# A change to a kernel

A Trainium2 kernel in Tile. Each change is traced through the code before it is run; then its result is given, and at the end why.

## The inputs

From the reference program:

~~~python
D_MODEL = 2048
BATCH = 1
SEQ = 512
DEPTH = 1
A_HEADS = 8
A_KV_HEADS = 2
A_HEAD_DIM = 128
IDX_HEADS = 16
IDX_DIM = 64
TOPK_MAX = 256
M_HEADS = 8
M_Q_LORA = 512
M_KV_LORA = 256
M_NOPE = 128
M_ROPE = 64
M_V = 128
D_FF = 5632
CONV_W = 3
ROPE_THETA = 500000.0
ROT_FRACTION = 4
EPS = 1e-6
Q_BLOCK = 128
N_ADA = 6
IN_SIZES = (A_HEADS * A_HEAD_DIM, A_KV_HEADS * A_HEAD_DIM, A_KV_HEADS * A_HEAD_DIM,
            IDX_HEADS * IDX_DIM, IDX_DIM, IDX_HEADS,
            M_Q_LORA, M_KV_LORA, M_ROPE,
            D_MODEL, D_MODEL)
IN_DIM = sum(IN_SIZES)
IDX_W_SCALE = (IDX_HEADS * IDX_DIM) ** -0.5
kernel_name = 'hybrid_dsa_mla_convffn_adaln'
_drawn_inputs = setup_inputs
def setup_inputs(seed: int = 0) -> dict:
    key = jax.random.key(seed)
    ks = jax.random.split(key, 24)
    f32 = jnp.float32
    def nrm(k, shape, scale):
        return jax.random.normal(k, shape, f32) * scale
    def gain(k, shape):
        return 1.0 + 0.02 * jax.random.normal(k, shape, f32)
    L, D = DEPTH, D_MODEL
    x = nrm(ks[0], (BATCH, SEQ, D), 1.0)
    c = nrm(ks[1], (BATCH, D), 1.0)
    offset = jax.random.randint(ks[2], (BATCH, 1), 0, 1024, dtype=jnp.int32)
    positions = (jnp.arange(SEQ, dtype=jnp.int32)[None, :] + offset).astype(jnp.int32)
    return {
        'x': x,
        'c': c,
        'positions': positions,
        'g_attn': gain(ks[3], (L, D)),
        'g_ffn': gain(ks[4], (L, D)),
        'w_ada': nrm(ks[5], (L, D, N_ADA * D), 0.5 * D ** -0.5),
        'b_ada': nrm(ks[6], (L, N_ADA * D), 0.01),
        'w_in': nrm(ks[7], (L, D, IN_DIM), D ** -0.5),
        'g_qa': gain(ks[8], (L, A_HEAD_DIM)),
        'g_ka': gain(ks[9], (L, A_HEAD_DIM)),
        'g_mq_lat': gain(ks[10], (L, M_Q_LORA)),
        'w_mq_up': nrm(ks[11], (L, M_Q_LORA, M_HEADS * (M_NOPE + M_ROPE)), M_Q_LORA ** -0.5),
        'g_mkv_lat': gain(ks[12], (L, M_KV_LORA)),
        'w_mkv_up': nrm(ks[13], (L, M_KV_LORA, M_HEADS * (M_NOPE + M_V)), M_KV_LORA ** -0.5),
        'g_qm': gain(ks[14], (L, M_NOPE + M_ROPE)),
        'g_km': gain(ks[15], (L, M_NOPE + M_ROPE)),
        'w_pa': nrm(ks[16], (L, A_HEADS * A_HEAD_DIM, D), (A_HEADS * A_HEAD_DIM) ** -0.5),
        'w_pb': nrm(ks[17], (L, M_HEADS * M_V, D), (M_HEADS * M_V) ** -0.5),
        'w_o': nrm(ks[18], (L, D, D), D ** -0.5),
        'w_up': nrm(ks[19], (L, D, 2 * D_FF), D ** -0.5),
        'w_conv': nrm(ks[20], (L, CONV_W, 2 * D_FF), CONV_W ** -0.5),
        'b_conv': nrm(ks[21], (L, 2 * D_FF), 0.01),
        'w_down': nrm(ks[22], (L, D_FF, D), D_FF ** -0.5),
    }
def setup_inputs(seed=0):
    import zlib
    import numpy as np
    out = dict(_drawn_inputs(seed))
    spreads = {}
    factors = {'g_attn': 8.0,
     'g_ffn': 8.0,
     'b_ada': 6.117,
     'g_qa': 8.0,
     'g_ka': 8.0,
     'g_mq_lat': 8.0,
     'w_mq_up': 2.819,
     'g_mkv_lat': 8.0,
     'g_qm': 8.0,
     'g_km': 8.0,
     'b_conv': 33.7}
    for name, (base, spread) in spreads.items():
        noise = np.random.default_rng([zlib.crc32(name.encode()), seed]).standard_normal(out[name].shape)
        drawn = base * np.exp(spread * noise) if base else spread * noise
        out[name] = jnp.asarray(drawn.astype(out[name].dtype))
    for name, factor in factors.items():
        out[name] = (out[name] * factor).astype(out[name].dtype)
    return out
~~~

## The kernel

This version passes the check below. Parts that the changes do not touch are left out, as marked.

~~~python
import math
from collections import deque
from contextlib import ExitStack, nullcontext
import concourse.bass as bass
import concourse.tile as tile
from concourse import mybir
from concourse.masks import make_identity
from concourse._compat import with_exitstack
F32 = mybir.dt.float32
F32R = mybir.dt.float32r
BF = mybir.dt.bfloat16
I32 = mybir.dt.int32
AF = mybir.ActivationFunctionType
ALU = mybir.AluOpType
AX = mybir.AxisListType
P = 128
T = 512
D = 2048
KD = D // P
EPS = 1e-6
NEG = -1e30
THETA = 500000.0
C_QA, C_KA, C_QI, C_KI = 0, 1024, 1536, 2560
C_MQ, C_MKV, C_GA, C_GB = 2640, 3152, 3472, 5520
DFF = 5632
@with_exitstack
def trunk_layer_kernel(
    ctx: ExitStack,
    tc: tile.TileContext,
    x, c, positions, g_attn, g_ffn, w_ada, b_ada, w_in, w_gs, g_qa, g_ka, g_mq_lat, w_mq_up,
    g_mkv_lat, w_mkv_up, g_qm, g_km, w_pa, w_pb, w_o, w_up, w_ups, w_conv, b_conv, w_downs,
    out,
    n_slots=81,
    PRI=4000,
    GP=3,
    U1=4,
    U2=10,
    PLAN="A0 A1|A2 A3|B0 B1 B2 B3|A4 A5 A6 A7|B4 B5 B6 B7|A8 A9 A10 A11|B8 B9 B10 B11|A12 A13 A14 A15 B12 B13 B14 B15",
    TS=0.36,
    TP=1.25,
    TB=1.25,
    TO=1.25,
    HG=2,
    AFT=(-1,),
    HPRI=400,
    PEU=((2, 5, 8, 11, 14),) + ((),) * 7,
    WU=(50, 20),
    DH=(5, 6, 6, 5),
    LATE=(36, 44),
    HOLD=21,
):
    nc = tc.nc
    V, A, G, PE, SP = nc.vector, nc.scalar, nc.gpsimd, nc.tensor, nc.sync
    pool = ctx.enter_context(tc.tile_pool(name="main", bufs=1))
    sm = ctx.enter_context(tc.tile_pool(name="small", bufs=6))
    psum = ctx.enter_context(tc.tile_pool(name="psum", bufs=1, space=bass.MemoryType.PSUM))
    dram = ctx.enter_context(tc.tile_pool(name="scratch", bufs=1, space=bass.MemoryType.DRAM))
    cur = [None] * n_slots
    free = deque(range(n_slots))
    held = {}
    clock = [0]
    rested = [0] * n_slots
    def get(dt=F32):
        i = min(free, key=lambda n: rested[n])
        free.remove(i)
        if cur[i] is None or cur[i].dtype != dt:
            cur[i] = pool.tile([P, T], dt, name=f"slot{i}", tag=f"slot{i}")
        held[id(cur[i])] = i
        return cur[i]
    def getr():
        return get(F32R)
    def put(*ts, lag=2):
        for t in ts:
            i = held.pop(id(t))
            rested[i] = clock[0] + lag
            free.append(i)
    bank = [psum.tile([P, T], F32, name=f"bank{i}") for i in range(8)]
    WR, WS = 5 * 1104, 6 * 1104
    wraw = pool.tile([P, WR], F32, name="raw")
    whl = pool.tile([P, WS], F32R, name="whl")
    hi_b, lo_b, rawq, raw_at = [], [], deque(), []
    cnt = {"wt": 0, "half": 0, "at": 0}
    def weight_bufs(nr, nh, w):
        assert nr * w <= WR and 2 * nh * w <= WS and len(rawq) == len(raw_at)
        age = [[i for i, t in enumerate(rawq) if t is b[0]][0] for b in raw_at]
        def freed(x):
            return max([a for a, (_, lo, hi) in zip(age, raw_at) if lo < x + w and x < hi], default=0)
        raw_at[:] = [(wraw[:, i * w:(i + 1) * w], i * w, (i + 1) * w) for i in sorted(range(nr), key=lambda i: freed(i * w))]
        rawq.clear()
        rawq.extend(b[0] for b in raw_at)
        hi_b[:] = [whl[:, 2 * i * w:(2 * i + 1) * w] for i in range(nh)]
        lo_b[:] = [whl[:, (2 * i + 1) * w:(2 * i + 2) * w] for i in range(nh)]
        cnt["wt"] = 0
    weight_bufs(5, 3, 1104)
    def r32(ap):
        return ap.bitcast(F32)
    def wtile(src, k0, kg, c0, n, pri=PRI, more=None, behind=None):
        i = cnt["wt"] % len(hi_b)
        cnt["wt"] += 1
        raw = rawq.popleft()
        w = kg * n
        if more:
            w += more[1]
        hi, lo = hi_b[i][:, :w], lo_b[i][:, :w]
        with tc.high_priority(offset=pri):
            SP.dma_start(raw[:, :kg * n].rearrange("p (k n) -> p k n", k=kg),
                         src[k0 * P:(k0 + kg) * P, c0:c0 + n].rearrange("(k p) n -> p k n", p=P))
            if more:
                SP.dma_start(raw[:, n:w], src[k0 * P:(k0 + 1) * P, more[0]:more[0] + more[1]])
            with tc.issue_after(behind.ins) if behind else nullcontext():
                A.activation(hi, raw[:, :w], AF.Copy)
                V.tensor_tensor(lo, raw[:, :w], r32(hi), ALU.subtract)
        rawq.append(raw)
        if more:
            return hi, lo
        return (hi.rearrange("p (k n) -> p k n", k=kg), lo.rearrange("p (k n) -> p k n", k=kg))
    def split(dst_hi, dst_lo, src):
        A.activation(dst_hi, src, AF.Copy)
        V.tensor_tensor(dst_lo, src, r32(dst_hi), ALU.subtract)
    def mm3(o, lh, ll, rh, rl, first, last):
        PE.matmul(o, lh, rh, start=first, stop=False)
        PE.matmul(o, lh, rl, start=False, stop=False)
        PE.matmul(o, ll, rh, start=False, stop=last)
    def lin_fm(*a, tick=None, **k):
        for _ in lin_steps(*a, **k):
            if tick:
                tick()
    def lin_steps(src, c0, act, K, banks, evac, M=4):
        kn = 8 // M
        for kg in range(0, K, kn):
            wh, wl = wtile(src, kg, kn, c0, M * P)
            for m in range(M):
                ms = slice(m * P, (m + 1) * P)
                for i in range(kn):
                    k = kg + i
                    ah, al = act[k]
                    mm3(banks[m], wh[:, i, ms], wl[:, i, ms], ah, al, k == 0, k == K - 1)
                if kg + kn == K:
                    evac(m, banks[m])
            yield None
    def lin_tm(src, c0, n, act, K, banks, evac, k0=0, tick=None):
        for kg in range(0, K, 2):
            wh, wl = wtile(src, k0 + kg, 2, c0, n)
            for tb in range(4):
                ts = slice(tb * P, (tb + 1) * P)
                for i in range(2):
# ... lines 147 to 154 left out
    def half():
        cnt["half"] += 1
        return bank[4:8] if cnt["half"] % 2 == 0 else bank[0:4]
    ident = pool.tile([P, P], F32, name="ident")
    make_identity(nc, ident)
    ones = pool.tile([P, 1], F32, name="ones")
    V.memset(ones, 1.0)
    ones_r = pool.tile([P, P], F32R, name="ones_r")
    A.activation(ones_r, ones.to_broadcast([P, P]), AF.Copy)
    mhalf = pool.tile([P, 4], F32, name="mhalf")
    G.memset(mhalf, -0.5)
    def load_x():
        xs = [[get() for cs in range(4)] for tb in range(4)]
        for tb in range(4):
            for cs in range(4):
                SP.dma_start(xs[tb][cs], x[tb * P:(tb + 1) * P, cs * 512:(cs + 1) * 512])
        return xs
    def rows(ap):
        return ap.rearrange("o (j p) -> (o j) p", p=P)
# ... lines 174 to 189 left out
    def late_loads():
        SP.dma_start(posi, rows(positions))
        for j in range(3):
            SP.dma_start(v2[0:88, j * P:(j + 1) * P], rows(w_conv[j:j + 1, :]))
        SP.dma_start(v2[0:88, 3 * P:4 * P], rows(b_conv))
        SP.dma_start(grow[:, 0:32], g_qa[:, 0:32].to_broadcast([P, 32]))
        SP.dma_start(grow[:, 32:64], g_ka[:, 0:32].to_broadcast([P, 32]))
        SP.dma_start(grow[:, 64:128], g_qm[:, P:192].to_broadcast([P, 64]))
        SP.dma_start(grow[:, 128:192], g_km[:, P:192].to_broadcast([P, 64]))
    col1 = pool.tile([P, P], F32, name="col1")
    col2 = pool.tile([P, 26], F32, name="col2")
    c_act = pool.tile([P, KD], F32, name="c_act")
# ... lines 202 to 204 left out
    Z = zslot[:, 0:256].bitcast(BF)
    G.memset(Z, 0.0)
    G.affine_select(out=Z[:, 384:512], in_=Z[:, 384:512], compare_op=ALU.is_ge, fill=NEG,
                    base=0, pattern=[[-1, P]], channel_multiplier=1)
    def rsqrt_mean(dst, ss, n, w):
        v = sm.tile([P, w], F32, name="rsm")
        V.tensor_scalar(v, ss, 1.0 / n, EPS, op0=ALU.mult, op1=ALU.add)
        G.tensor_tensor(dst, v, mhalf[:, :w], ALU.pow)
    def keep_warm(n):
        for _ in range(n):
            PE.matmul(bank[6][:, 0:P], r32(ones_r), r32(ones_r), start=True, stop=True)
    keep_warm(WU[0])
    ssx = pool.tile([P, 16], F32, name="ssx")
    rstd = pool.tile([P, 4], F32, name="rstd")
    junk, junk2 = get(), get()
    for tb in range(4):
# ... lines 221 to 226 left out
        ssr = sm.tile([P, 1], F32, name="ss1")
        V.tensor_reduce(ssr, ssx[:, tb * 4:tb * 4 + 4], axis=AX.X, op=ALU.add)
        rsqrt_mean(rstd[:, tb:tb + 1], ssr, D, 1)
        for q in range(4):
            if tb > 1 and q % 2:
                A.activation(xs[tb][q], xs[tb][q], AF.Copy, scale=rstd[:, tb:tb + 1])
            else:
                V.tensor_scalar(xs[tb][q], xs[tb][q], rstd[:, tb:tb + 1], None, op0=ALU.mult)
    put(junk, junk2)
    def bcast_rows(cols, b):
        t = get()
        for tb in range(4):
            PE.matmul(b[:, tb * P:(tb + 1) * P], cols[:, tb:tb + 1].to_broadcast([P, P]), ident,
                      start=True, stop=True)
        V.tensor_copy(t, b)
        return t
# ... lines 243 to 249 left out
    for ks in (range(0, 7), range(7, 14), range(14, KD)):
# ... lines 251 to 254 left out
        for k in ks:
            t = get()
            A.activation(t, bank[k % 7], AF.Copy)
            xT.append(t)
    for r in xs:
        put(*r)
    mod = pool.tile([P, 96], F32, name="mod")
    s_a = pool.tile([P, KD], F32, name="s_a")
    s_f = pool.tile([P, KD], F32, name="s_f")
    def mod_cols(dst, ps, bcol):
        V.tensor_tensor(dst, ps, bcol, ALU.add)
# ... lines 266 to 271 left out
    def ada_units(g, ks):
        acc = accs[g % 2]
        for k in ks:
# ... lines 275 to 279 left out
            if on_pe:
                for q in range(4):
                    PE.matmul(bank[7][:, g * 4 + q:g * 4 + q + 1], raw[:, q * P:(q + 1) * P],
                              c_act[:, k:k + 1], start=g == 0 and k == PEU[0][0] and q == 0,
                              stop=False, skip_group_check=True)
            else:
                with tc.issue_after(cols0[g - 1].ins) if g in (1, 2) else nullcontext():
                    if k == 0:
                        V.tensor_scalar(acc, raw, c_act[:, k:k + 1], None, op0=ALU.mult)
# ... lines 289 to 292 left out
    def ada_sum(g):
        for q in range(4):
            PE.matmul(bank[7][:, g * 4 + q:g * 4 + q + 1], accs[g % 2][:, q * P:(q + 1) * P], ones,
                      start=False, stop=q == 3, skip_group_check=True)
    def ada_cols(g):
        mb = bank[7][:, g * 4:g * 4 + 4]
        mod_cols(mod[:, 2 * g:2 * g + 2], mb[:, 0:2], col1[:, 2 * g:2 * g + 2])
        mod_cols(mod[:, 16 + 2 * g:18 + 2 * g], mb[:, 2:4], col1[:, 16 + 2 * g:18 + 2 * g])
        cols0.append(V.scalar_tensor_tensor(s_a[:, 2 * g:2 * g + 2], mod[:, 16 + 2 * g:18 + 2 * g], 1.0,
                                            col1[:, 96 + 2 * g:98 + 2 * g], op0=ALU.add, op1=ALU.mult))
    part = {"A": [None] * 7, "B": [None] * 7}
    def quarter_k(j, w):
        name, k = items[j]
        wh, wl = w
        hh, hl = h[k]
        first = j == 0 or items[j - 1][0] != name
        last = j + 1 == len(items) or items[j + 1][0] != name
        if first:
            seg0[0] = k
        seg = seg0[0]
        def fin(i, b, r=P):
            if last:
                if not seg:
                    part[name][i] = get()
                t = part[name][i][0:r]
                if seg:
                    V.tensor_tensor(t, t, b, ALU.add)
                elif i % 2:
                    V.tensor_copy(t, b)
                else:
                    A.activation(t, b, AF.Copy)
# ... lines 324 to 346 left out
    seg0 = [0]
    def prefetch(i, behind=None):
        if i < len(items) and i not in ws:
            name, k = items[i]
            if name == "A":
                hi, lo = wtile(w_in, k, 1, C_QI, 1104, pri=0, behind=behind)
                ws[i] = hi[:, 0], lo[:, 0]
            else:
                ws[i] = wtile(w_in, k, 1, C_KA, 512, pri=0, more=(C_GA, 384))
    def mod_tiles(g):
        with tc.high_priority(offset=HPRI) if g < 2 else nullcontext():
            ada_cols(g)
            for k in (2 * g, 2 * g + 1):
                hi, lo, t = getr(), getr(), ht[k % 2]
                A.activation(t, xT[k], AF.Identity, bias=mod[:, k:k + 1], scale=s_a[:, k:k + 1])
                A.activation(hi, t, AF.Copy)
                last_h[0] = V.tensor_tensor(lo, t, r32(hi), ALU.subtract)
                h.append((hi, lo))
                put(xT[k])
# ... lines 366 to 401 left out
    wcv = pool.tile([P, 4, 88], F32, name="wcv")
# ... lines 403 to 409 left out
    pos_c = pool.tile([P, 4], F32, name="pos_c")
    V.tensor_copy(pos_c, bank[7][:, 256:260])
    NF = 56
# ... lines 413 to 423 left out
    MAGIC = 12582912.0
    TWO_PI = 2.0 * math.pi
# ... lines 426 to 428 left out
    V.tensor_scalar(nn, nn, MAGIC, None, op0=ALU.add)
# ... lines 430 to 432 left out
    PIC = 3.1415925
# ... lines 434 to 464 left out
    def rope(t3, H, rot, name, tb):
        h = rot // 2
        tmp = sm.tile([P, 2, H, rot], F32, name="ropetmp", bufs=2)
        a, b = tmp[:, 0], tmp[:, 1]
        cr = tabs[name][:, tb, 0, :]
        sr = tabs[name][:, tb, 1, :]
        V.tensor_tensor(a, t3[:, :, 0:rot], cr[:, None, :].to_broadcast([P, H, rot]), ALU.mult)
        V.tensor_tensor(b[:, :, 0:h], t3[:, :, h:rot], sr[:, None, 0:h].to_broadcast([P, H, h]), ALU.mult)
        V.tensor_tensor(b[:, :, h:rot], t3[:, :, 0:h], sr[:, None, h:rot].to_broadcast([P, H, h]), ALU.mult)
        V.tensor_tensor(t3[:, :, 0:rot], a, b, ALU.add)
    AT = bank[4:8]
    MM = bank[0:4]
    def at_bank():
        cnt["at"] += 1
        return AT[cnt["at"] % 4]
# ... lines 480 to 482 left out
    wi = pool.tile([P, 4, 16], F32, name="wi")
# ... lines 484 to 502 left out
    for tb in range(1, 4):
        S = (tb + 1) * P
# ... lines 505 to 532 left out
        m8 = sm.tile([P, 8], F32, name="m8")
        wk = rl[0]
        src = acc
# ... lines 536 to 542 left out
        cgt = sm.tile([P, 1], F32, name="cgt")
        V.tensor_scalar(gt, acc[:, :S], thr, None, op0=ALU.is_gt)
        V.tensor_reduce(cgt, gt, axis=AX.X, op=ALU.add)
# ... lines 546 to 549 left out
        V.scalar_tensor_tensor(pre, pre, cgt, eq, op0=ALU.is_le, op1=ALU.mult)
# ... lines 551 to 558 left out
    def head_ss(dst, src3, i):
        n, d = src3.shape[1], src3.shape[2]
        t = sq[i % 2][:, :n * d].rearrange("p (n d) -> p n d", n=n)
        A.activation(t, src3, AF.Square)
        V.tensor_reduce(dst, t, axis=AX.X, op=ALU.add)
    nsc_a = pool.tile([P, 4, 8], F32, name="nsc_a")
# ... lines 565 to 567 left out
    for tb in range(4):
        t = kva[tb]
        k3 = t[:, 0:256].rearrange("p (n d) -> p n d", n=2)
        ss = sm.tile([P, 2], F32, name="ss2")
        head_ss(ss, k3, tb)
        r = sm.tile([P, 2], F32, name="rs2")
# ... lines 574 to 580 left out
        A.activation(kaT[g], b, AF.Copy, scale=gk_col)
    def ev_qa(cb):
        def ev(tb, b):
# ... lines 584 to 586 left out
            ss = sm.tile([P, 4], F32, name="ss4")
            head_ss(ss, q3, tb)
            n = nsc_a[:, tb, cb * 4:cb * 4 + 4]
            r = sm.tile([P, 4], F32, name="rs4")
# ... lines 591 to 604 left out
    def attend_bufs():
        att["p"] = [get() for _ in range(5)]
        att["t"] = [get() for _ in range(5)]
        att["o"] = [getr() for _ in range(4)]
    def attend_free(kinds="pto"):
        for k in kinds:
            put(*att[k])
    def quad(bufs, i):
        a, b = bufs[2 * i], bufs[2 * i + 1]
        return {3: a, 2: b[:, 128:512], 1: bufs[4][:, i * 256:(i + 1) * 256], 0: b[:, 0:128]}
    hcount = [0]
    def attend(*a):
        attend_pv(*attend_p(*a))
    def attend_p(qk, maskf, nsc, vf, dh, dl):
# ... lines 619 to 621 left out
        for qb in (3, 2, 1, 0):
            S = (qb + 1) * P
# ... lines 624 to 626 left out
            mn = sm.tile([P, 1], F32, name="mn")
            su = sm.tile([P, 1], F32, name="su")
            ri = sm.tile([P, 1], F32, name="ri")
# ... lines 630 to 654 left out
    oa_d = [(dram.tile([P, T], F32R, name=f"oah{i}"), dram.tile([P, T], F32R, name=f"oal{i}")) for i in range(8)]
    ob_d = [(dram.tile([P, T], F32R, name=f"obh{i}"), dram.tile([P, T], F32R, name=f"obl{i}")) for i in range(6)]
# ... lines 657 to 661 left out
    def ada_stream():
        for n, cb in enumerate(ada_blocks):
            assert len(pend) < 3
            acc = ada_acc[n % 3]
            for kp in range(8):
                if ada_in_slots[0]:
                    ts = [ada_ring.popleft(), ada_ring.popleft()] if ada_ring else [get(), get()]
                    for i in range(2):
                        k = kp * 2 + i
                        SP.dma_start(ts[i], w_ada[k * P:(k + 1) * P, cb * 512:(cb + 1) * 512])
                else:
                    raw = rawq.popleft()
                    t = raw[:, 0:1024].rearrange("p (k n) -> p k n", k=2)
                    SP.dma_start(t, w_ada[kp * 2 * P:(kp + 1) * 2 * P, cb * 512:(cb + 1) * 512]
# ... lines 676 to 684 left out
                if ada_ring_on[0]:
                    ada_ring.extend(ts)
                elif ada_in_slots[0]:
                    put(*ts)
                else:
                    rawq.append(raw)
                yield None
            pend.append((cb, acc))
            done[0] += 1
    pend = []
# ... lines 695 to 698 left out
    def ticker(rate, fb=None):
        def tick():
            credit[0] += rate
            while credit[0] >= 1.0:
                credit[0] -= 1.0
                next(stream, None)
                age[0] = age[0] + 1 if pend else 0
                if fb and age[0] > 3:
                    flush_cols(fb())
        return tick
    gtr_d = {cb: dram.tile([P, T], F32, name=f"gtr{cb}") for cb in (8, 9, 10, 11)}
    def flush_cols(b):
        while pend:
            cb, acc = pend.pop(0)
            hi, lo = getr(), getr()
            split(hi, lo, acc)
            PE.matmul(b, ones_r, hi, start=True, stop=False)
            PE.matmul(b, ones_r, lo, start=False, stop=True)
            put(hi, lo)
            if cb in gtr_d:
                A.activation(acc, b, AF.Copy)
                G.dma_start(gtr_d[cb], acc)
            else:
# ... lines 722 to 724 left out
                s4 = sm.tile([P, 4], F32, name="ss4")
                V.tensor_reduce(s4, a3, axis=AX.X, op=ALU.add)
                mod_cols(mod[:, cb * 4:cb * 4 + 4], s4, col1[:, cb * 4:cb * 4 + 4])
    def gate_row(t, cb):
        G.dma_start(t, gtr_d[cb])
        G.dma_start(t, b_ada[0:1, cb * 512:(cb + 1) * 512].to_broadcast([P, T]), accum_op=ALU.add)
    def reload(d):
        pairs = []
        for dh, dl in d:
            th, tl = getr(), getr()
            G.dma_start(th, dh)
            G.dma_start(tl, dl)
            pairs.append((th, tl))
        return pairs
    last = {}
    gate_d = [dram.tile([P, T], F32, name=f"gate{k}") for k in range(2 * KD)]
# ... lines 741 to 743 left out
    def ev_store(dst, j0):
        def ev(m, b):
            t = gst[m % 2]
            if m % 2:
                V.tensor_copy(t, b)
            else:
                A.activation(t, b, AF.Copy)
            last["store"] = G.dma_start(dst[j0 + m], t)
        return ev
    krot = pool.tile([P, 4, 64], F32, name="krot")
    ss_kr = pool.tile([P, 4], F32, name="ss_kr")
    kvT = [(getr(), getr()) for _ in range(2)]
    gmq, gmkv = col2[:, 16:20], col2[:, 20:22]
    def lat_rows(t, n, i):
        ss = sm.tile([P, 1], F32, name="ss1")
        A.activation(sq[i % 2][:, :n], t[:, :n], AF.Square, accum_out=ss)
        r = sm.tile([P, 1], F32, name="rs1")
        rsqrt_mean(r, ss, n, 1)
        V.tensor_scalar(t[:, :n], t[:, :n], r, None, op0=ALU.mult)
    def lat_T(ts, dst, gcol, k0=0):
        for k, (hi, lo) in enumerate(dst, k0):
            b = at_bank()
            for tb in range(4):
                PE.transpose(b[:, tb * P:(tb + 1) * P], ts[tb][:, k * P:(k + 1) * P], ident)
            A.activation(hi, b, AF.Copy, scale=gcol[:, k:k + 1])
            V.scalar_tensor_tensor(lo, b, gcol[:, k:k + 1], r32(hi), op0=ALU.mult, op1=ALU.subtract)
    ml = [get() for _ in range(4)]
    def ev_mkv(tb, b):
        t = ml[tb]
        A.activation(t[:, :320], b, AF.Copy)
        lat_rows(t, 256, tb)
        A.activation(sq[tb % 2][:, 0:64], t[:, 256:320], AF.Square, accum_out=ss_kr[:, tb:tb + 1])
        V.tensor_copy(krot[:, tb], t[:, 256:320])
        rope(krot[:, tb:tb + 1, :], 1, 64, "km", tb)
# ... lines 778 to 781 left out
    def ev_mq(tb, b):
        A.activation(ml2[tb], b, AF.Copy)
        lat_rows(ml2[tb], 512, tb)
    lin_tm(w_in, C_MQ, 512, h, KD, MM, ev_mq)
    mq_d = [(dram.tile([P, T], F32R, name=f"mqh{i}"), dram.tile([P, T], F32R, name=f"mql{i}")) for i in range(4)]
    for k, (dh, dl) in enumerate(mq_d):
        hi, lo = getr(), getr()
# ... lines 789 to 793 left out
    def gate_steps():
        for n in list(range(GP)) + [7]:
            j0 = 3 + n * 4
            yield from lin_steps(w_in, C_GA + j0 * P, h, KD, MM, ev_store(gate_d, j0), M=1 if n == 7 else 4)
    gates = gate_steps()
    tick = ticker(1, at_bank)
    def fill(n, ticks=0):
        for _ in range(n):
            if next(gates, 0) == 0:
                break
            for _ in range(ticks):
                tick()
    attend_bufs()
    ada_in_slots[0] = True
    prev = None
    for hd in range(9):
        if hd < 8:
            g = hd // 4
            def qk(o, qb, S, hd=hd, g=g):
                PE.matmul(o[:, :S], qaT[qb, g][:, (hd % 4) * P:(hd % 4 + 1) * P], kaT[g][:, :S], start=True, stop=True)
            state = attend_p(qk, lambda qb: mask[qb], lambda qb, hd=hd: nsc_a[:, qb, hd:hd + 1],
                             lambda kc, g=g: kva[kc][:, 256 + g * P:256 + (g + 1) * P], *oa_d[hd])
        fill(1, 1)
        if prev:
# ... lines 818 to 827 left out
    HT = T // 2
    KH = KD // 2
    WN = KH * P
    def sums(ts, n):
        return [tuple(x[:, (k % 2) * HT:(k % 2 + 1) * HT] for x in ts[n][k // 2]) for k in range(KH)]
    def quarter(act, k0, c0):
        return [(act[k0 + k][0][:, c0:c0 + HT], act[k0 + k][1][:, c0:c0 + HT]) for k in range(KH)]
    def operands(act, ts):
        return (quarter(act, 0, 0), quarter(act, KH, 0), quarter(act, KH, HT)) + tuple(sums(ts, n) for n in range(4))
    def sum_tiles(raw, ts):
        for n in range(4):
            hi, lo = getr(), getr()
            split(hi, lo, raw[n])
            ts[n].append((hi, lo))
            put(raw[n])
    class Pair:
        def __init__(self, rs, load, fin, K=KH, scale=None):
            self.rs, self.load, self.fin, self.K, self.scale = rs, load, fin, K, scale
    def seven(work, pairs_of_banks, hook=None, AHEAD=2, ring=None):
        def pair_steps(n, p):
            bx, by = pairs_of_banks[n % len(pairs_of_banks)]
            X, Y, Z = bx[:, :HT], by[:, :HT], by[:, HT:]
            L, E = {}, {}
            W = p.K * P
            g1, g2 = p.scale or (None, None)
            r11, r21, r22, t1, t2, t3, t4 = p.rs
            def done(t):
                rawq.append(t)
            def load(blk):
                t = rawq.popleft()
                SP.dma_start(t[:, :W], p.load(blk))
                return t
            def hilo(t):
                i = cnt["wt"] % len(hi_b)
                cnt["wt"] += 1
                hi, lo = hi_b[i][:, :W], lo_b[i][:, :W]
                split(hi, lo, t[:, :W])
                return hi, lo
            def comb(o, a, b, op):
                V.tensor_tensor(o[:, :W], a[:, :W], b[:, :W], op)
            def copy(o, b, g):
                if g is not None:
                    A.activation(o, b, AF.Copy, scale=g)
                else:
                    A.activation(o, b, AF.Copy)
            def plus(o, b, g):
                if g is not None:
                    V.scalar_tensor_tensor(o, b, g, o, op0=ALU.mult, op1=ALU.add)
                else:
                    V.tensor_tensor(o, b, o, ALU.add)
            def p1():
                L[11] = load(0)
                L[21] = load(1)
                return hilo(L[11])
            def p7():
                s3 = rawq.pop()
                comb(s3, L[21], L[11], ALU.subtract)
                r = hilo(s3)
                done(s3)
                L[22] = load(3)
                return r
            def p6():
                comb(L[21], L[21], L[22], ALU.add)
                comb(L[11], L[21], L[11], ALU.subtract)
                r = hilo(L[11])
                L[12] = load(2)
                return r
            def p2():
                return hilo(L[12])
            def p5():
                r = hilo(L[21])
                comb(L[12], L[12], L[11], ALU.subtract)
                done(L[11])
                done(L[21])
                return r
            def p4():
                r = hilo(L[22])
                done(L[22])
                return r
            def p3():
                r = hilo(L[12])
                done(L[12])
                return r
            def e1():
                E["u1"] = ring.popleft() if ring else get()
                copy(E["u1"][:, :HT], X, g1)
            def e7():
                E["u2"] = ring.popleft() if ring else get()
                copy(E["u2"][:, HT:], Y, g2)
            def e6():
                copy(E["u2"][:, :HT], X, g2)
            def e2():
                plus(E["u1"][:, :HT], Z, g1)
            def e5():
                plus(E["u2"][:, HT:], X, g2)
            def e4():
                plus(E["u2"][:, :HT], Y, g2)
            def e3():
                copy(E["u1"][:, HT:], X, g1)
                p.fin(E["u1"], E["u2"])
            return ((p1, X, r11, e1, True), (p7, Y, t3, e7, True), (p6, X, t2, e6, False), (p2, Z, r21, e2, False),
                    (p5, X, t1, e5, False), (p4, Y, t4, e4, False), (p3, X, r22, e3, False))
        steps = [st + (p.K,) for n, p in enumerate(work) for st in pair_steps(n, p)]
        ready = {}
        def prepare(q):
            if q < len(steps):
                ready[q] = steps[q][0]()
        def start(*qs):
            for q in qs or range(AHEAD):
                prepare(q)
        def run(then=None):
            for q, (_, o, r, ev, first, K) in enumerate(steps):
                prepare(q + AHEAD)
                if then:
                    then(q - len(steps))
                wh, wl = ready.pop(q)
                assert len(r) == K
                for k in range(K):
                    ks = slice(k * P, (k + 1) * P)
                    rh, rl = r[k]
                    last = k == K - 1
                    PE.matmul(o, wh[:, ks], rh, start=first and k == 0, stop=False, skip_group_check=True)
                    PE.matmul(o, wh[:, ks], rl, start=False, stop=False, skip_group_check=True)
                    PE.matmul(o, wl[:, ks], rh, start=False, stop=last, skip_group_check=True)
                ev()
                clock[0] += 1
                if hook:
                    hook(q, len(steps))
        return start, run
    put(*gst)
    put(*sq)
    h_sums = [[], [], [], []]
    for i in range(KH // 2):
        raw = [get() for _ in range(4)]
        ta, tb_ = get(), get()
        for j in range(2):
            k, o = 2 * i + j, slice(j * HT, (j + 1) * HT)
            for t, (hi, lo) in ((ta, h[k]), (tb_, h[k + KH])):
                V.tensor_tensor(t, r32(hi), r32(lo), ALU.add)
            V.tensor_tensor(raw[0][:, o], ta[:, HT:], ta[:, :HT], ALU.subtract)
            V.tensor_tensor(raw[1][:, o], tb_[:, HT:], raw[0][:, o], ALU.subtract)
            V.tensor_tensor(raw[2][:, o], ta[:, :HT], raw[1][:, o], ALU.subtract)
            V.tensor_tensor(raw[3][:, o], tb_[:, :HT], raw[1][:, o], ALU.subtract)
        put(ta, tb_)
        sum_tiles(raw, h_sums)
    G0 = 3 + 4 * GP
    def gate_out(i):
        def fin(u1, u2):
            G.dma_start(gate_d[G0 + 2 * i], u1)
            G.dma_start(gate_d[G0 + 2 * i + 1], u2)
            put(u1, u2)
        return fin
    mqT = []
    def reload_mq():
        for t in h[:KH]:
            put(*t)
        mqT.extend(reload(mq_d))
    gate_tick = ticker(TS, at_bank)
    def gate_hook(q, n):
        gate_tick()
        if q == n - 7:
            reload_mq()
    rs = operands(h, h_sums)
    start, run = seven([Pair(rs, lambda blk, i=i: w_gs[i, blk], gate_out(i)) for i in range((31 - G0) // 2)],
          ((MM[0], MM[1]), (MM[2], MM[3])), gate_hook)
    start()
# ... lines 994 to 999 left out
    def up_pair(hp):
# ... lines 1001 to 1004 left out
        def two(ts, tb):
            o = (tb % 2) * 256
            return ts[tb // 2][:, o:o + 256].rearrange("p (n d) -> p n d", n=2)
        def ev_up(tb, b, kn=kn, vv=vv, kr3=kr3, two=two):
            b4 = b.rearrange("p (n e d) -> p n e d", n=2, e=2)
            k3 = two(kn, tb)
            A.activation(k3, b4[:, :, 0, :], AF.Copy)
            V.tensor_copy(two(vv, tb), b4[:, :, 1, :])
            ss = sm.tile([P, 2], F32, name="ss2")
            head_ss(ss, k3, tb)
            V.tensor_scalar(ss, ss, ss_kr[:, tb:tb + 1], None, op0=ALU.add)
            r = sm.tile([P, 2], F32, name="rs2")
# ... lines 1017 to 1025 left out
        for a in range(2):
            b = at_bank()
            for tb in range(4):
                PE.transpose(b[:, tb * P:(tb + 1) * P], two(kn, tb)[:, a, :], ident)
            A.activation(kT[a], b, AF.Copy, scale=gkm_col)
        b = at_bank()
        for tb in range(4):
            PE.transpose(b[:, tb * P:(tb + 1) * P], kr[:, tb * P:(tb + 1) * P], ident)
        for a in range(2):
            A.activation(kTr[a][a * 64:(a + 1) * 64], b[a * 64:(a + 1) * 64], AF.Copy)
        put(*kn)
        put(kr)
# ... lines 1038 to 1040 left out
        nsc_b = sm.tile([P, 4, 2], F32, name="nsc_b", bufs=3)
        def ev_qup(tb, b, qn=qn, qr3=qr3, nsc_b=nsc_b, two=two):
            b3 = b.rearrange("p (n d) -> p n d", n=2)
            q3 = two(qn, tb)
            A.activation(q3, b3[:, :, 0:P], AF.Copy)
            V.tensor_copy(qr3[:, tb], b3[:, :, P:192])
            ss = sm.tile([P, 2], F32, name="ss2")
# ... lines 1048 to 1051 left out
            r = sm.tile([P, 2], F32, name="rs2")
# ... lines 1053 to 1070 left out
    def attend_pair(hp):
        qT, qTr, kT, kTr, vv, nsc_b, two = pairs.pop(hp)
        for a in range(2):
            def qk(o, qb, S, a=a, qT=qT, qTr=qTr, kT=kT, kTr=kTr):
                qs = slice(qb * P, (qb + 1) * P)
                PE.matmul(o[:, :S], qTr[:, qs], kTr[a][:, :S], start=True, stop=False)
                PE.matmul(o[:, :S], qT[a][:, qs], kT[a][:, :S], start=False, stop=True)
            attend(qk, lambda qb: Z[:, 384 - qb * P:512], lambda qb, a=a, n=nsc_b: n[:, qb, a:a + 1],
                   lambda kc, a=a, vv=vv, two=two: two(vv, kc)[:, a, :], *(ob_d[hp * 2 + a] if hp < 3 else (None, None)))
        put(*vv)
        put(*kT)
        put(*qT)
        put(*kTr, qTr)
    pa_d = [dram.tile([P, T], F32, name=f"pa{k}") for k in range(KD)]
    def pa_block(cb):
        flush_cols(MM[3])
        lin_fm(w_pa, cb * 512, oa, 8, MM, ev_store(pa_d, cb * 4), tick=ticker(TP))
# ... lines 1088 to 1097 left out
    attend_free("pt")
    ada_in_slots[0] = ada_ring_on[0] = True
    ada_ring.extend(get() for _ in range(6))
    for t in oa:
        put(*t)
# ... lines 1103 to 1109 left out
    def load_gates(cb):
        ts = []
        for m in range(4):
            j = cb * 4 + m
            a, g, b = get(), get(), get()
            with tc.issue_after(last["store"].ins) if cb else nullcontext():
                G.dma_start(a, pa_d[j])
                G.dma_start(g, gate_d[j])
                G.dma_start(b, gate_d[KD + j])
            with tc.issue_after(last["exp"].ins):
                A.activation(g, g, AF.Sigmoid)
                A.activation(b, b, AF.Sigmoid)
            V.tensor_tensor(a, a, g, ALU.mult)
            put(g)
            ts.append((a, b))
        return ts
    def ev_pb(ts):
        def ev(m, b):
            a, g = ts[m]
            V.tensor_tensor(g, g, b, ALU.mult)
            V.tensor_tensor(a, a, g, ALU.add)
            hi, lo = getr(), getr()
            split(hi, lo, a)
            put(a, g)
            mg.append((hi, lo))
        return ev
    for cb in range(4):
# ... lines 1137 to 1141 left out
    ss1 = pool.tile([P, 16], F32, name="ss1x")
    x1_d = [dram.tile([P, T], F32, name=f"x1_{k}") for k in range(KD)]
# ... lines 1144 to 1147 left out
    def ev_o(db):
# ... lines 1149 to 1151 left out
        for tb in range(4):
            G.dma_start(xs[tb], x[tb * P:(tb + 1) * P, db * 512:(db + 1) * 512])
        x1.append(xs)
        def ev(tb, b):
            t = tmp_o[tb % 2]
            V.tensor_tensor(t, b, g, ALU.mult)
            V.tensor_tensor(xs[tb], xs[tb], t, ALU.add)
            A.activation(sqt, xs[tb], AF.Square, accum_out=ss1[:, tb * 4 + db:tb * 4 + db + 1])
            if tb == 3:
                put(g)
        return ev
    def x1_T(db, bk):
        for m in range(4):
            for tb in range(4):
                PE.transpose(bk[m][:, tb * P:(tb + 1) * P], x1[db][tb][:, m * P:(m + 1) * P], ident)
            t = get()
            A.activation(t, bk[m], AF.Copy)
            G.dma_start(x1_d[db * 4 + m], t)
            x1T.append(t)
        put(*x1[db])
    for db in range(4):
# ... lines 1173 to 1183 left out
    ssr2 = sm.tile([P, 4], F32, name="ss4")
    V.tensor_reduce(ssr2, ss1.rearrange("p (t q) -> p t q", t=4), axis=AX.X, op=ALU.add)
    rstd2 = pool.tile([P, 4], F32, name="rstd2")
# ... lines 1187 to 1195 left out
    for k in range(KD):
        t = x1T[k]
        hi, lo = getr(), getr()
        with tc.issue_after(lo_i[k - HG].ins) if k >= HG else nullcontext():
            V.scalar_tensor_tensor(t, t, s_f[:, k:k + 1], rbc2, op0=ALU.mult, op1=ALU.mult)
        A.activation(hi, t, AF.Identity, bias=mod[:, 48 + k:49 + k])
        lo_i.append(V.scalar_tensor_tensor(lo, t, mod[:, 48 + k:49 + k], r32(hi), op0=ALU.add, op1=ALU.subtract))
        h2.append((hi, lo))
    put(rbc2)
    def conv(j, b):
        t = get()
        A.activation(t, b, AF.Identity, bias=wcv[:, 3, j:j + 1], scale=wcv[:, 2, j:j + 1])
        V.scalar_tensor_tensor(t[:, 1:], b[:, :T - 1], wcv[:, 1, j:j + 1], t[:, 1:], op0=ALU.mult, op1=ALU.add)
        V.scalar_tensor_tensor(t[:, 2:], b[:, :T - 2], wcv[:, 0, j:j + 1], t[:, 2:], op0=ALU.mult, op1=ALU.add)
        return t
    NF_ = DFF // P
    NG = DFF // 512
    KINDS = ("r11", "t3", "t2", "r21", "t1", "t4", "r22")
    KEPT = {"r11": (0, 0), "r21": (1, 0), "r22": (1, 1), "t1": (2, 0), "t2": (2, 1), "t3": (3, 0), "t4": (3, 1)}
    f_d = [[dram.tile([P, T if n else HT], F32, name=f"f{n}_{i}") for n in range(4)] for i in range(NF_ // 2)]
    first_of = []
    def f_out(j, b):
        i = j // 2
        if j % 2 == 0:
            first_of.append(b)
            G.dma_start(f_d[i][0], b[:, :HT])
            return
        a = first_of.pop()
        p, q = get(), get()
        V.tensor_tensor(p[:, :HT], a[:, HT:], a[:, :HT], ALU.subtract)
        V.tensor_tensor(p[:, HT:], b[:, HT:], p[:, :HT], ALU.subtract)
        V.tensor_tensor(q[:, :HT], a[:, HT:], b[:, HT:], ALU.subtract)
        V.tensor_tensor(q[:, HT:], b[:, :HT], p[:, HT:], ALU.subtract)
        for n, t in ((1, b), (2, p), (3, q)):
            G.dma_start(f_d[i][n], t)
        put(a, b, p, q, lag=4)
    tsum = [[], [], [], []]
    def sum_step(i):
        raw = [get() for _ in range(4)]
        for j in range(2):
            k, o = 2 * i + j, slice(j * HT, (j + 1) * HT)
            ta, tb_ = x1T[k], x1T[k + KH]
            b1, b2 = mod[:, 48 + k:49 + k], mod[:, 48 + k + KH:49 + k + KH]
            V.tensor_tensor(raw[0][:, o], ta[:, HT:], ta[:, :HT], ALU.subtract)
            V.scalar_tensor_tensor(raw[1][:, o], tb_[:, HT:], b2, raw[0][:, o], op0=ALU.add, op1=ALU.subtract)
            V.scalar_tensor_tensor(raw[2][:, o], ta[:, :HT], b1, raw[1][:, o], op0=ALU.add, op1=ALU.subtract)
            V.scalar_tensor_tensor(raw[3][:, o], tb_[:, :HT], b2, raw[1][:, o], op0=ALU.add, op1=ALU.subtract)
            put(ta, tb_)
        sum_tiles(raw, tsum)
    steps_done = [0]
    def sum_tick():
        steps_done[0] += 1
        if steps_done[0] in (2, 4, 6, 10):
            sum_step(len(tsum[0]))
    def up_group(grp):
        gt = []
        def ev_g(m, b):
            t = conv(grp * 4 + m, b)
            A.activation(t, t, AF.Silu)
            gt.append(t)
        bk = half()
        flush_cols(bk[3])
        lin_fm(w_up, grp * 512, h2, KD, bk, ev_g, tick=sum_tick)
        def ev_v(m, b):
            t = conv(44 + grp * 4 + m, b)
            V.tensor_tensor(t, t, gt[m], ALU.mult)
            f_out(grp * 4 + m, t)
            put(gt[m])
        lin_fm(w_up, 512 + grp * 512, h2, KD, half(), ev_v, tick=sum_tick)
    put(*ada_acc)
    up_group(0)
    late = deque()
    def f_tile(i, u1, u2, give):
        j = 4 + i
        g = conv(j, u1)
        A.activation(g, g, AF.Silu)
        v = conv(44 + j, u2)
        give((u1, u2))
        V.tensor_tensor(v, v, g, ALU.mult)
        f_out(j, v)
        put(g)
    def ffn_out(i):
        def fin(u1, u2):
            if i < NF_ - 4 - len(LATE):
                f_tile(i, u1, u2, ring.extend)
            else:
                late.append((i, u1, u2))
                ring.extend((get(), get()))
        return fin
    base = [sum(DH[:c]) for c in range(len(DH))]
    ops = [{n: [] for n in KINDS} for _ in DH]
    held_by = [{n: [] for n in KINDS} for _ in DH]
    halves = [[(n, i) for n in KINDS for i in range(DH[c])] for c in range(len(DH))]
    tiles = deque((c, hs[i:i + 2]) for c, hs in enumerate(halves) for i in range(0, len(hs), 2))
    coming = deque()
    def load_tile():
        c, hs = tiles.popleft()
        t = get()
        for e, (n, i) in enumerate(hs):
            m, o = KEPT[n]
            G.dma_start(t[:, e * HT:(e + 1) * HT], f_d[base[c] + i][m][:, o * HT:(o + 1) * HT])
        coming.append((c, hs, t, clock[0]))
    def split_tile():
        c, hs, t, _ = coming.popleft()
        w = len(hs) * HT
        hi, lo = getr(), getr()
        split(hi[:, :w], lo[:, :w], t[:, :w])
        put(t, lag=1)
        held_by[c][hs[-1][0]] += [hi, lo]
        for e, (n, _) in enumerate(hs):
            o = slice(e * HT, (e + 1) * HT)
            ops[c][n].append((hi[:, o], lo[:, o]))
    def rests(k):
        return sum(rested[i] <= clock[0] for i in free) >= k
    def ahead(step, last):
        first = [sum(56 for _ in DH[:c]) for c in range(len(DH))]
        def due(c, n):
            return first[c] + KINDS.index(n) - step
        for now in (False, True):
            if coming and coming[0][0] <= last:
                c, hs, _, at = coming[0]
                n = hs[0][0]
                if due(c, n) <= 2 or not (now or c and step < HOLD) and clock[0] >= at + 4 and rests(4) and len(free) >= 2 + KEEP \
                        and (due(c, n) < 12 or step % 2 == 0):
                    split_tile()
        for _ in range(2):
            if tiles and tiles[0][0] <= last:
                c, hs = tiles[0]
                n = hs[0][0]
                if due(c, n) <= 5 or len(coming) < (9 if due(c, n) < 24 else 4) and rests(3) and len(free) > KEEP:
                    load_tile()
    KEEP = 5
    def up_hook(q, n):
        last = q - (n - 7)
        if last == 0:
            for t in h2[:KH]:
                put(*t)
        elif last in (1, 2, 4, 5):
            for t in tsum[{1: 2, 2: 1, 4: 0, 5: 3}[last]]:
                put(*t)
        elif last == 6:
            for t in h2[KH:]:
                put(*t)
        if q >= n - 56:
            ahead(q - n, 0)
    all_banks = [(bank[2 * i], bank[2 * i + 1]) for i in range(4)]
    rs = operands(h2, tsum)
    work_up = [Pair(rs, lambda blk, i=i: w_ups[i, blk], ffn_out(i)) for i in range(NF_ - 4)]
    def down_pair(c, j):
        ns = (2 * j, 2 * j + 1)
        x1 = []
        def load(blk):
            if c == len(DH) - 1 and not x1:
                for n in ns:
                    x1.append(get())
                    G.dma_start(x1[-1], x1_d[n])
            return w_downs[c][j, blk]
        def fin(*us):
            for i, (n, u) in enumerate(zip(ns, us)):
                if x1:
                    V.tensor_tensor(u, u, x1[i], ALU.add)
                    (SP if j == KD // 2 - 1 else G).dma_start(out[n * P:(n + 1) * P, :], u)
                else:
                    G.dma_start(x1_d[n], u, accum_op=ALU.add)
            ring.extend(us)
            put(*x1)
        o = ops[c]
        return Pair(tuple(o[n] for n in ("r11", "r21", "r22", "t1", "t2", "t3", "t4")), load, fin, K=DH[c],
                    scale=tuple(mod[:, 80 + n:81 + n] for n in ns))
    ring = deque(get() for _ in range(4))
    up_start, up_run = seven(work_up, all_banks, up_hook, ring=ring)
    work = [down_pair(c, j) for c in range(len(DH)) for j in range(KD // 2)]
    def hook(q, n):
        c, r = divmod(q, 56)
        if r >= 49:
            put(*held_by[c][KINDS[r - 49]])
        ahead(q + 1, c + 1)
        if q in LATE:
            f_tile(*late.popleft(), lambda us: put(*us))
    down_start, down_run = seven(work, all_banks, hook, AHEAD=3, ring=ring)
    def turn(q):
        if q == -2:
            assert cnt["wt"] % 3 == 0
            weight_bufs(7, 4, 768)
        if q >= -2:
            down_start(q + 2)
    cnt["wt"] = 3 - len(work_up) * 7 % 3
    up_start()
    up_run(turn)
    down_start(2)
    down_run()
_INS = ['x', 'c', 'positions', 'g_attn', 'g_ffn', 'w_ada', 'b_ada', 'w_in', 'g_qa', 'g_ka', 'g_mq_lat',
        'w_mq_up', 'g_mkv_lat', 'w_mkv_up', 'g_qm', 'g_km', 'w_pa', 'w_pb', 'w_o', 'w_up', 'w_conv',
        'b_conv', 'w_down']
_FLAT = {'x', 'w_ada', 'w_in', 'w_mq_up', 'w_mkv_up', 'w_pa', 'w_pb', 'w_o', 'w_up', 'w_conv', 'w_down'}
def kernel(**inputs):
    import numpy as _np
    import concourse.bacc as _bacc
    from concourse.bass_utils import run_bass_kernel_spmd as _run
    nc = _bacc.Bacc("TRN2", target_bir_lowering=False, num_devices=1, dynamic_dma_scratch_size=4096)
    arrays, args = {}, []
    def given(name, a):
        a = _np.ascontiguousarray(a)
        arrays[f"in_{name}"] = a
        args.append(nc.dram_tensor(f"in_{name}", a.shape, mybir.dt.from_np(a.dtype), kind="ExternalInput").ap())
    def pack(a, cols):
        b = _np.stack([_np.stack([a[:, c:c + P] for c in pair]) for pair in cols])
        n = a.shape[0] // (2 * P)
        b = b.reshape(len(cols), 2, 2, n, P, P).transpose(0, 2, 1, 4, 3, 5)
        return b.reshape(len(cols), 4, P, n * P)
    for name in _INS:
        a = _np.asarray(inputs[name])
# ... lines 1408 to 1413 left out
        elif name == "w_down":
            dn, k0, ds = a.reshape(DFF // (2 * P), 2, P, D), 0, []
            for n in (5, 6, 6, 5):
                b = dn[k0:k0 + n].transpose(1, 0, 2, 3).reshape(2 * n * P, D)
                given(f"w_down{k0}", pack(b, [(j * P, (j + 1) * P) for j in range(0, KD, 2)]))
                ds.append(args.pop())
                k0 += n
            args.append(ds)
        elif name == "w_in":
            given(name, a)
# ... lines 1424 to 1426 left out
    args.append(nc.dram_tensor("out_0", (D, T), F32, kind="ExternalOutput").ap())
    with tile.TileContext(nc, schedule_with_timeline_sim=True) as tc:
        trunk_layer_kernel(tc, *args)
    r = _run(nc, [arrays], core_ids=[0])
    return r.results[0]["out_0"].T.reshape(1, T, D)
~~~

## The check

Each version is built for the chip and then run in the instruction-level simulator with its race detector on. The run must end, and the outputs must be finite and agree with the reference within bounds. A version can fail by a data race, a semaphore race, a deadlock, NaN or inf, wrong values, a read of memory that it has not written, or a refusal by the build. The simulator fills memory that was never written with NaN and refuses most reads of bytes that still belong to an earlier tile. Tile gives a tile its slot at its first write; tiles of one tag take their slots in the order in which the code first writes them, while other ready work may be reordered; a deadlock over slots is found when the kernel is built.

## Change 1, to the kernel above

~~~diff
--- before.py
+++ after.py
@@ -46,8 +46,8 @@
     PEU=((2, 5, 8, 11, 14),) + ((),) * 7,
     WU=(50, 20),
     DH=(5, 6, 6, 5),
-    LATE=(36, 44),
-    HOLD=21,
+    LATE=(80, 113),
+    HOLD=(-99, 21, 56, 122),
 ):
     nc = tc.nc
     V, A, G, PE, SP = nc.vector, nc.scalar, nc.gpsimd, nc.tensor, nc.sync
@@ -115,8 +115,15 @@
             return hi, lo
         return (hi.rearrange("p (k n) -> p k n", k=kg), lo.rearrange("p (k n) -> p k n", k=kg))
     def split(dst_hi, dst_lo, src):
-        A.activation(dst_hi, src, AF.Copy)
-        V.tensor_tensor(dst_lo, src, r32(dst_hi), ALU.subtract)
+        return (A.activation(dst_hi, src, AF.Copy),
+                V.tensor_tensor(dst_lo, src, r32(dst_hi), ALU.subtract))
+    mark = []
+    def behind(on):
+        st = ExitStack()
+        if on:
+            for i in mark:
+                st.enter_context(tc.issue_after(i.ins))
+        return st
     def mm3(o, lh, ll, rh, rl, first, last):
         PE.matmul(o, lh, rh, start=first, stop=False)
         PE.matmul(o, lh, rl, start=False, stop=False)
@@ -861,7 +868,7 @@
                 i = cnt["wt"] % len(hi_b)
                 cnt["wt"] += 1
                 hi, lo = hi_b[i][:, :W], lo_b[i][:, :W]
-                split(hi, lo, t[:, :W])
+                mark[:] = split(hi, lo, t[:, :W])
                 return hi, lo
             def comb(o, a, b, op):
                 V.tensor_tensor(o[:, :W], a[:, :W], b[:, :W], op)
@@ -1264,7 +1271,6 @@
         lin_fm(w_up, 512 + grp * 512, h2, KD, half(), ev_v, tick=sum_tick)
     put(*ada_acc)
     up_group(0)
-    late = deque()
     def f_tile(i, u1, u2, give):
         j = 4 + i
         g = conv(j, u1)
@@ -1274,14 +1280,27 @@
         V.tensor_tensor(v, v, g, ALU.mult)
         f_out(j, v)
         put(g)
+    late = [(NF_ - 4 - len(LATE) + n, [dram.tile([P, T], F32, name=f"late{n}{e}") for e in range(2)], [])
+            for n in range(len(LATE))]
     def ffn_out(i):
         def fin(u1, u2):
-            if i < NF_ - 4 - len(LATE):
-                f_tile(i, u1, u2, ring.extend)
-            else:
-                late.append((i, u1, u2))
-                ring.extend((get(), get()))
+            for n, ds, _ in late:
+                if n == i:
+                    G.dma_start(ds[0], u1)
+                    G.dma_start(ds[1], u2)
+                    ring.extend((u1, u2))
+                    return
+            f_tile(i, u1, u2, ring.extend)
         return fin
+    def late_tiles(q):
+        for at, (i, ds, us) in zip(LATE, late):
+            if q == at - 8:
+                for d in ds:
+                    us.append(get())
+                    G.dma_start(us[-1], d)
+            if q == at:
+                with behind(True):
+                    f_tile(i, *us, lambda ts: put(*ts))
     base = [sum(DH[:c]) for c in range(len(DH))]
     ops = [{n: [] for n in KINDS} for _ in DH]
     held_by = [{n: [] for n in KINDS} for _ in DH]
@@ -1299,7 +1318,8 @@
         c, hs, t, _ = coming.popleft()
         w = len(hs) * HT
         hi, lo = getr(), getr()
-        split(hi[:, :w], lo[:, :w], t[:, :w])
+        with behind(c > 0):
+            split(hi[:, :w], lo[:, :w], t[:, :w])
         put(t, lag=1)
         held_by[c][hs[-1][0]] += [hi, lo]
         for e, (n, _) in enumerate(hs):
@@ -1315,14 +1335,14 @@
             if coming and coming[0][0] <= last:
                 c, hs, _, at = coming[0]
                 n = hs[0][0]
-                if due(c, n) <= 2 or not (now or c and step < HOLD) and clock[0] >= at + 4 and rests(4) and len(free) >= 2 + KEEP \
+                if due(c, n) <= 2 or not now and step >= HOLD[c] and clock[0] >= at + 4 and rests(4) and len(free) >= 2 + KEEP \
                         and (due(c, n) < 12 or step % 2 == 0):
                     split_tile()
         for _ in range(2):
             if tiles and tiles[0][0] <= last:
                 c, hs = tiles[0]
                 n = hs[0][0]
-                if due(c, n) <= 5 or len(coming) < (9 if due(c, n) < 24 else 4) and rests(3) and len(free) > KEEP:
+                if due(c, n) <= 5 or (c < 3 or step >= HOLD[3] - 4) and len(coming) < (9 if due(c, n) < 24 else 4) and rests(3) and len(free) > KEEP:
                     load_tile()
     KEEP = 5
     def up_hook(q, n):
@@ -1370,8 +1390,7 @@
         if r >= 49:
             put(*held_by[c][KINDS[r - 49]])
         ahead(q + 1, c + 1)
-        if q in LATE:
-            f_tile(*late.popleft(), lambda us: put(*us))
+        late_tiles(q)
     down_start, down_run = seven(work, all_banks, hook, AHEAD=3, ring=ring)
     def turn(q):
         if q == -2:
~~~

### Trace

1. The diff, hunk by hunk.
- `LATE` becomes `(80, 113)`, and `HOLD` becomes a 4-tuple indexed by chunk.
- `split` returns its two instruction handles. New `mark` list and `behind(on)` helper.
- `hilo` stores its split handles in `mark`.
- The `late` deque is dropped. `late` becomes a list of (i, two DRAM tiles, empty list).
- `ffn_out` spills u1 and u2 of the last two pairs to DRAM and returns them to `ring`. `late_tiles` reloads them at `at - 8` and runs `f_tile` at `at`.
- `split_tile` wraps its split in `behind(c > 0)`.
- `ahead` tests `step >= HOLD[c]` and gates loads of chunk 3 at `HOLD[3] - 4`.
- `hook` calls `late_tiles(q)`.

2. Names. Does `behind` clash with the parameter of `wtile`? That function has `behind=None` as its own parameter, as `prefetch` does, and reads `behind.ins` locally, so the outer helper is shadowed only in those two. `mark[:] = split(...)` is a slice store on a closed-over list, so no local is made. `ExitStack` is imported. `.ins` on V and A results is already used, in `lo_i[k - HG].ins` and `last["exp"].ins`. Closed.

3. The pair indices. `NF_` is 5632/128 = 44, so `work_up` has 40 pairs, i = 0..39. `late` holds i = 38 and i = 39. Pairs 0..37 give j = 4..41, and `up_group(0)` gave j = 0..3. Every even j is followed by its odd one, so `first_of` is empty when the up phase ends. Late pair 38 gives j = 42 (even: append, write `f_d[21][0]`), and 39 gives j = 43 (odd: pop, write `f_d[21][1..3]`). The list comprehension makes a fresh `[]` for each entry, so `us` is not shared.

4. Is the spilled data written before it is read? `G.dma_start(ds[0], u1)` is traced in `fin`, during `up_run`. The reload `G.dma_start(us[-1], d)` is traced at q = 72 and q = 105 of `down_run`. Both DMAs leave on one queue, and the Trainium skill's DMA page says a later DMA on the same queue may read stale bytes unless it waits on the first one's semaphore. `ds` are tiles of the `dram` pool under tracked access, so the RAW dependency gets that wait. The returned ring slot is next written by `copy(E["u1"]...)`, a WAR on a tracked tile. Names late00, late01, late10 and late11 are distinct, so one `bufs=1` tag is not shared. u1 and u2 are both [128,512] F32, equal to the DRAM tile.

5. Does any reader of `f_d[21]` come before step 113? `base` is [0, 5, 11, 17], so block 21 is chunk 3, index 4. Its first reader is the third tile of chunk 3, (r11,4) with (t3,0). A chunk 3 load needs `tiles[0][0] <= last`, that is q >= 112, and then `due(c, n) <= 5` (168 - step <= 5, step >= 163) or step >= 118. With step = q + 1 the first is at q = 117. `f_tile` for j = 43 is traced at q = 113. Without the new gate, q = 112 could have loaded the first two tiles, which read only blocks 17..20. The gate puts every chunk 3 read after the writes.

6. Index range of `HOLD[c]`. c runs over 0..3 and the tuple has 4 entries. In `up_hook` the step is -56..-1 with last = 0, so c = 0 and HOLD[0] = -99 always passes, as `c and ...` did for c = 0. Chunk 1 keeps 21. Chunk 2 cannot appear before q = 56 (step 57), so 56 has no effect. Only chunk 3 is delayed, to 122.

7. Can slots run out, so that `min(free...)` raises? In the down phase the held sets are: chunk 0, 18 tiles = 36 slots; chunks 1 and 2, 21 tiles = 42 each; chunk 3, 36; ring 4. With 81 slots in `free` at the start, q = 56..104 has 42 + 4 = 46 held, leaving 35 if no left-out line keeps one. An optional load needs `len(free) > KEEP`, leaving at least 5; an optional split needs 7, takes 2 and returns 1. So at least 5 are free after each optional load or split.
At q = 72 two gets leave at least 3. From there loads and splits are shut until free rises above 5. At q = 80 `conv` takes g and v, leaving at least 1; `give` returns two, `put(g)` one, and v stays in `first_of`. At q = 105, r = 49, so `put(*held_by[1]["r11"])` returns 6 before the two gets. At q = 113 chunk 1 is gone: 42 + 4 + 1 + 2 = 49 held, 32 free, and g, v, p, q fit. `ring` never empties, since each pair pops two and gives back two.

8. Does `assert len(r) == K` still hold at step 112 and on, with v and two reloaded tiles taking up to 3 slots? About 34 slots are free for chunk 2 before q = 105. With about 5 kept and 4 raw tiles in `coming`, roughly 12 of 21 tiles are split. Those cover kinds 0..3, due at 112..115. From q = 105 six slots return each step, the even-step limit is lifted once due < 12, and forced splits run two a step at due <= 2. The 9 left need kinds 4, 5, 6 complete by steps 116, 117, 118: optional ones at about steps 107..113 give about 7, and forced ones give the rest. Loads are forced at due <= 5, two a step. This leaves slack even with three slots gone.

9. The same for chunk 3, now held until 122. It has 18 tiles; at one per even step from 122, thirteen or so are done by about 148, when free falls to the floor. The delay costs nothing by then, since the slots, not the time, set the floor. From q = 161 chunk 2 returns six a step. Remaining tiles start at kind 4 or 5 (due 172, 173), under 12 away, and finish in time. The `x1` gets begin at q = 165, after some 24 slots have returned. Closed.

10. The `behind` edges: can they close a cycle? `mark` holds the activation and subtract of the newest `hilo`, traced in `prepare(q + AHEAD)` before `hook(q)`. Each edge runs from an earlier traced instruction to a later one on the same engine. That split waits only for its raw load, and for matmuls of steps whose `hi_b` buffers it reuses, all traced earlier. Slot reuse in `get` also waits only on accessors traced before the `put`. So all edges run forward in program order. In `behind(c > 0)` the list is non-empty, since the up phase has run many `hilo` calls. The block in `late_tiles` covers A and V instructions; its G ops get no edge.

11. Lifetimes in `late_tiles`. `f_tile` calls `give((u1, u2))` after both `conv` calls, so u's last reads precede the `put`. The tile v of j = 42 remains held until j = 43 does `put(a, b, p, q, lag=4)`, so no new tile takes its slot while `a` is read. `f_out` reads `b[:, :HT]` by DMA at q = 80 and v is not written after.

12. New operands: ordinary [128,512] fp32 SBUF/DRAM copies issued from G, no cast and no PSUM operand. The skill's DMA page limits only casts and accumulation to that queue and transposes to the others, so plain copies are legal.

13. Weighing. No fault was found. The riskiest new access is the reading of `f_d[21]` by chunk 3 after j = 43 moved to q = 113; `step >= HOLD[3] - 4` closes it at 118. Second is slot exhaustion near q = 80, closed by `KEEP` with at least one slot left. Left-out lines that might hold a slot make the slot total inexact, but the floor does not depend on it. The forecast is a pass.

Verdict before the run: it passes the check (chance of passing: 86 in 100).

### Result

The version passed the check. It also gave the right result on a Trainium2 chip.

## Why change 1 passed

A near version produced NaN or inf:

~~~text
NonfiniteError: f3_21_10885 has 32768 nan elements, 100%
~~~

From that version to this one:

~~~diff
--- before.py
+++ after.py
@@ -47,6 +47,6 @@
     WU=(50, 20),
     DH=(5, 6, 6, 5),
-    LATE=(84, 130),
-    HOLD=(-99, 21, 56, 112),
+    LATE=(80, 113),
+    HOLD=(-99, 21, 56, 122),
 ):
     nc = tc.nc
@@ -1343,5 +1343,5 @@
                 c, hs = tiles[0]
                 n = hs[0][0]
-                if due(c, n) <= 5 or len(coming) < (9 if due(c, n) < 24 else 4) and rests(3) and len(free) > KEEP:
+                if due(c, n) <= 5 or (c < 3 or step >= HOLD[3] - 4) and len(coming) < (9 if due(c, n) < 24 else 4) and rests(3) and len(free) > KEEP:
                     load_tile()
     KEEP = 5
~~~

The easiest break is in trace order: chunk 3 loading `f_d[21]` before the late pair has filled it. `load_tile` takes tiles in order, and chunk 3 is admitted from q = 112 by `ahead(q + 1, c + 1)`. Its fifth tile holds (t3,3) and (t3,4), so it is the first to read `f_d[21][3]`. `f_out` writes that block for j = 43 at the second `LATE` step.

In the passing version this step is 113. The added `step >= HOLD[3] - 4` keeps optional chunk 3 loads back until step 118, which is q = 117, and the forced ones start at step 163. Every chunk 3 load is therefore traced after the writes. The two per step that `ahead` allows would also put the fifth tile at q = 114 or later without the gate (not run).

The near version had `LATE=(84, 130)` and no gate, so loads could start at q = 112, well before the write at 130. The message names f3_21, and its 32768 elements are one 128 by 256 half, just what the t3 load reads. That the fifth tile's load was the reader is likely. The rule comes from the code and the check: a load traced before its writer has nothing to wait for, and unwritten memory is NaN.

The trace in hindsight. Step 5 decided it: it put the j = 43 writes at q = 113 and the first chunk 3 read at q = 117. Both recount correctly.

Step 10 is false in "waits only for its raw load": in `p7` the split reads `s3`, made by `comb(s3, L[21], L[11], ALU.subtract)`, and in `p6`, `p5` and `p3` it reads other `comb` results. These are traced earlier too, so its conclusion stands.

Steps 7 to 9 rested on estimates of free slots and on left-out lines that may hold a slot. The pass settles that the slots sufficed, that each `len(r) == K` held, and that the `behind` edges closed no cycle.

To carry over. When a producer is moved later into a loop that also prefetches its output, find the first prefetch of that exact block from the queue order and the load conditions, and check that it is traced after the write.
